# Two-sequence transformer trunk with gated recurrence, attention and feed-forward layers

A Trainium2 kernel in Tile, and a series of changes to it. Each change is traced through the code, then its result is given.

The kernel keeps 768 tokens as six blocks of 128 and runs feed-forward, gated-recurrence (`hgrn`) and attention (`swa`) layers over them. Large products use seven sub-products on sums and differences of quarter blocks, and their fp32 operands are split into a high and a low F32R part so that three TensorE matmuls stand for one. In `hgrn`, generators are interleaved: `weave` steps the scan of one head and draws pieces of `feed`, which holds the projections of the later heads and then the gate projection of `tok_quad`. ScalarE and VectorE evacuate PSUM; most activations live in one "big" tag of 21 SBUF slots. Tile accesses, taken in the order of the code, give the dependencies between the engines.

## The inputs

The reference program's inputs, by name, type and shape:

~~~text
x_prompt: float32 [1, 512, 1024]
x_sample: float32 [1, 256, 1024]
norm_g: float32 [2, 3, 1024]
final_norm_g: float32 [1024]
ffn_w1: float32 [2, 2, 1024, 5632]
ffn_w2: float32 [2, 2, 2816, 1024]
hg_w_in: float32 [1, 1024, 5120]
hg_w_o: float32 [1, 1024, 1024]
hg_g_norm: float32 [1, 1024]
hg_lb: float32 [2, 2, 1024]
sw_w_qkv: float32 [1, 1024, 1536]
sw_w_o: float32 [1, 1024, 1024]
sw_sinks: float32 [1, 16]
na_w_qkv: float32 [0, 1024, 3072]
na_w_o: float32 [0, 1024, 1024]
na_rpb: float32 [0, 16, 15, 31]
~~~

## The kernel

This version passes the check below. Parts that the changes do not touch are left out, as marked.

~~~python
import itertools
import math
from contextlib import ExitStack, nullcontext
import concourse.bass as bass
import concourse.tile as tile
from concourse import mybir
from concourse._compat import with_exitstack
F32 = mybir.dt.float32
F32R = mybir.dt.float32r
U8 = mybir.dt.uint8
AF = mybir.ActivationFunctionType
ALU = mybir.AluOpType
AX = mybir.AxisListType
P = 128
D = 1024
DFF = 2816
NC = D // P
NF = DFF // P
TA, TB = 512, 256
T = TA + TB
NBLK = T // P
EPS = 1e-6
HEADS = 8
LEVELS = 7
KV = 4
GQ = 4
HD = 64
RD = 16
NEG = -3.0e38
SEQS = ((0, TA), (TA, TB))
H = T // 2
HB = H // P
PLAIN = 2
GROUPS = (NF - PLAIN) // 4
WBUFS = 8
RAWBUFS = 4
SLOTS = 21
RING = 1024
PACKED = 1
UP = ("p1", "p7", "p2", "p5", "p4", "p6", "p3")
TOK = ("p1", "p2", "p7", "p6", "p5", "p4", "p3")
LEAD = ((0, 0), (0, 3), (0, 4), (1, 0))
DOWN = ("p1", "p2", "p5", "p4", "p7", "p6", "p3")
FACTOR = {"p1": "b00", "p2": "b10", "p3": "b11", "p4": "t4", "p5": "t1", "p6": "t2", "p7": "t3"}
class Trunk:
    def __init__(self, ctx, tc, consts):
        self.tc, self.nc = tc, tc.nc
        pool = lambda name, **kw: ctx.enter_context(tc.tile_pool(name=name, bufs=1, **kw))
# ... lines 49 to 60 left out
    def name(self, s):
        self.uid += 1
        return f"{s}_{self.uid}"
    def ps(self, n=512):
        t = self.pp.tile([P, 512], F32, tag="ps", name=self.name("ps"), bufs=8)
        return t[:, :n]
    def tmp(self, n, dt=F32):
        tag, bufs, size = ("tA", 8, TA) if n > TB else ("tB", 2, TB)
        t = self.tp.tile([P, size], dt, tag=tag, name=self.name(tag), bufs=bufs)
        return t[:, :n]
    def big(self, shape, dt=F32):
        return self.ap.tile(shape, dt, tag="big", name=self.name("big"), bufs=SLOTS)
    def stat(self, n, bufs=16):
        t = self.sp.tile([P, 8], F32, tag="stat", name=self.name("stat"), bufs=bufs)
        return t[:, :n]
    def xt(self):
        return self.xp.tile([P, D], F32, tag="x", name=self.name("x"), bufs=NBLK)
    def pairs(self, tiles):
        return [[(t[:, 0, lo : lo + n], t[:, 1, lo : lo + n]) for t in tiles] for lo, n in SEQS]
    def setup(self, consts):
# ... lines 81 to 83 left out
        self.eps = cp.tile([P, 1], F32, name="eps")
# ... lines 85 to 89 left out
        self.identr = cp.tile([P, P], F32R, name="ident_r")
# ... lines 91 to 100 left out
        self.cols = cp.tile([P, n], F32, name="cols")
        nc.vector.tensor_copy(self.cols, pt)
    def load_tables(self):
        nc, cp = self.nc, self.cp
        sinks = self.consts[5]
        self.nsinks = cp.tile([P, KV * GQ], F32, name="nsinks")
        nc.scalar.dma_start(self.nsinks, sinks.partition_broadcast(P))
        nc.gpsimd.tensor_scalar(self.nsinks, self.nsinks, -1.0, 1.0, ALU.mult, ALU.mult)
    def load_masks(self):
        raw = self.big([P, LEVELS + 1, P])
        self.masks = self.tp.tile([P, LEVELS + 1, P], U8, tag="tB", name=self.name("masks"), bufs=2)
        self.nc.scalar.dma_start(raw, self.consts[1])
        self.nc.gpsimd.tensor_copy(self.masks, raw)
    def load_bands(self):
        t = self.big([P, 8 * RD + 3 * P])
        self.rope = t[:, : 8 * RD].rearrange("p (b i d) -> p b i d", i=2, d=RD)
        self.nc.scalar.dma_start(self.rope, self.consts[2])
        self.band = t[:, 8 * RD :]
        self.nc.scalar.dma_start(self.band, self.consts[3])
    def plan(self, key, src, shape):
        self.queue.append((key, (src,), shape, None))
    def plan_quad(self, key, srcs, shape, order):
        self.queue.append((key, srcs, shape, order))
    def into(self, out, src):
        self.nc.gpsimd.dma_start(out, src, accum_op=ALU.add)
    def load_next(self):
# ... lines 127 to 131 left out
        for src in srcs:
            t = self.wp.tile([P, 1024], F32, tag="wr", name=self.name("wr"), bufs=RAWBUFS)
# ... lines 134 to 143 left out
    def wtile(self):
        return self.wp.tile([P, 1024], F32R, tag="w", name=self.name("w"), bufs=WBUFS)
    def plain_steps(self, key, raw, shape):
        def go():
            n = shape[0] * shape[1]
            hi, lo = (self.wtile()[:, :n].rearrange("p (a b) -> p a b", a=shape[0]) for _ in range(2))
            self.nc.scalar.copy(hi, raw)
            self.nc.vector.tensor_sub(lo, raw, hi.bitcast(F32))
            self.staged[key] = (hi, lo, 2)
        return [(2, go)]
    def quad_steps(self, key, raws, srcs, order):
# ... lines 155 to 164 left out
        for i, src in enumerate(three):
            t = self.wp.tile([P, 512], F32, tag="s3", name=self.name("s3"), bufs=2)
# ... lines 167 to 169 left out
        self.into(a21, a22)
        def split(name, srcs, eng=None):
            if up:
                w = self.wtile()
                hi, lo = w[:, :512], w[:, 512:]
            else:
                hi, lo = self.wtile(), self.wtile()
            n = srcs[0].shape[-1]
            for i, src in enumerate(srcs):
                h, l = (t[:, i * n : (i + 1) * n] for t in (hi, lo))
                nc.scalar.copy(h, src)
                (eng or nc.vector).tensor_sub(l, src, h.bitcast(F32))
            view = lambda t: t.rearrange("p (a b) -> p a b", a=4 if up else 2)
            self.staged[(*key, name)] = (view(hi), view(lo), 1 if up else 2)
# ... lines 184 to 188 left out
        def step(name):
            if name in before:
                pin(add[before[name]]())
            split(name, own[name], nc.gpsimd if up and name == "p5" else None)
            if name in behind:
                pin(add[behind[name]]())
        return [(1 if up else 2, lambda name=name: step(name)) for name in order]
    def tok_steps(self, key, srcs):
        nc = self.nc
        flat = lambda t: t.rearrange("p a b -> p (a b)")
        def fetch(src):
            t = self.wp.tile([P, 1024], F32, tag="wr", name=self.name("wr"), bufs=RAWBUFS)
            nc.sync.dma_start(t.rearrange("p (a b) -> p a b", a=2), src[0])
            parts = [[t], [self.tmp(512), self.tmp(512)]]
            for a, t in enumerate(parts[1]):
                self.last_load = nc.sync.dma_start(t, src[1][:, a, :])
            return parts
        a11, a12, a21, a22 = (fetch(src) for src in srcs)
        more = self.big([P, 2, 512])
        s3 = [
            [self.wp.tile([P, 512], F32, tag="s3", name=self.name("s3"), bufs=2) for _ in range(2)],
# ... lines 210 to 244 left out
    def take(self, key):
        while key not in self.staged:
            self.stage_next()
        return self.staged[key][:2]
    def release(self, key):
        self.held -= self.staged.pop(key)[2]
    def done(self, key):
        self.release(key)
        self.ahead()
    def ahead(self):
        while self.queue or self.loaded:
            if not self.loaded:
                self.load_next()
            if self.held + self.loaded[0][1][0][0] > WBUFS:
                return
            self.stage_next()
    def later(self, *steps):
        self.deferred += steps
    def run_later(self, n=1):
        for _ in range(min(n, len(self.deferred))):
            self.deferred.pop(0)()
    def mm3(self, out, a, b, first, last):
        nc = self.nc
        nc.tensor.matmul(out, a[0], b[0], start=first, stop=False)
        nc.tensor.matmul(out, a[0], b[1], start=False, stop=False)
        nc.tensor.matmul(out, a[1], b[0], start=False, stop=last)
    def split(self, src, hi, lo):
        self.nc.scalar.copy(hi, src)
        self.nc.vector.tensor_sub(lo, src, hi.bitcast(F32))
    def load_x(self, srcs):
        nc = self.nc
        self.x = [None] * NBLK
        last = None
        blocks = [srcs[s][lo : lo + P, :] for s, (_, n) in enumerate(SEQS) for lo in range(0, n, P)]
        for b, src in enumerate(blocks):
            self.x[b] = self.xt()
            with self.tc.issue_after(last) if last else nullcontext():
                last = nc.sync.dma_start(self.x[b], src).ins
            if b == HB - 1:
# ... lines 284 to 286 left out
                last = self.last_load.ins
        order = None
        for b in range(HB):
            with self.tc.issue_after(order) if order else nullcontext():
# ... lines 291 to 296 left out
        self.load_tables()
        def rest():
            for b in range(HB, NBLK):
                self.norm_block(b)
            for part in range(2):
                for kp in range(2):
                    self.block(part, 0, 0)
                    o = self.ops[(f"b{part}0", kp)].bitcast(F32)
                    nc.vector.tensor_add(self.tn[(part, 0)][:, kp], o[:, :, 0, :], o[:, :, 1, :])
        self.later(rest, lambda: self.turn(1, 0, 0), lambda: self.turn(1, 1, 0), self.sums)
    def norm_block(self, b, vector=False):
        nc = self.nc
        xn, r = self.big([P, D]), self.stat(1)
        if vector:
            nc.vector.tensor_tensor_reduce(xn, self.x[b], self.x[b], 1.0, 0.0, ALU.mult, ALU.add, r)
        else:
            nc.scalar.activation(xn, self.x[b], AF.Square, accum_out=r)
        last = nc.scalar.activation(r, r, AF.Sqrt, bias=self.eps, scale=1.0 / D).ins
        nc.vector.reciprocal(r, r)
        nc.vector.tensor_scalar(xn, self.x[b], r, None, ALU.mult)
        self.xn[b] = xn
        return last
    def turn(self, half, part, row, first=False):
        nc = self.nc
        feeds_ffn = row != 4
        if half == 0 and part == 0:
            if feeds_ffn:
                self.h = None
                self.ops = {}
                self.tn = {}
            else:
                self.h = [self.big([P, 2, T], F32R) for _ in range(NC)]
        for m in range(4 * part, 4 * part + 4):
            pt = self.ps(H)
            for i in range(HB):
                src = self.xn[HB * half + i][:, m * P : (m + 1) * P]
                nc.tensor.transpose(pt[:, i * P : (i + 1) * P], src, self.ident)
            g = self.cols[:, row * NC + m : row * NC + m + 1]
            if first:
                name, kp = f"b{part}{half}", m % 4 // 2
                if (name, kp) not in self.ops:
                    self.ops[(name, kp)] = self.big([P, 2, 2, H], F32R)
                hi, lo = self.operand(name, m % 4)
                nc.scalar.activation(hi, pt, AF.Copy, scale=g)
                nc.vector.scalar_tensor_tensor(lo, pt, g, hi.bitcast(F32), ALU.mult, ALU.subtract)
                continue
            if feeds_ffn:
                nc.scalar.activation(self.block(part, half, m % 4), pt, AF.Copy, scale=g)
                continue
            hi, lo = (self.h[m][:, i, half * H : (half + 1) * H] for i in range(2))
            nc.scalar.activation(hi, pt, AF.Copy, scale=g)
            nc.vector.scalar_tensor_tensor(lo, pt, g, hi.bitcast(F32), ALU.mult, ALU.subtract)
        if feeds_ffn and not first:
            for kp in range(2):
                self.put(f"b{part}{half}", kp, self.tn[(part, half)][:, kp])
    def block(self, part, half, k):
        if (part, half) not in self.tn:
            self.tn[(part, half)] = self.big([P, 2, 2, H])
        return self.tn[(part, half)][:, k // 2, k % 2, :]
    def put(self, name, kp, src):
        t = self.ops[(name, kp)] = self.big([P, 2, 2, H], F32R)
        self.split(src, t[:, :, 0, :], t[:, :, 1, :])
    def operand(self, name, k, ops=None):
        t = (ops or self.ops)[(name, k // 2)]
        return t[:, k % 2, 0, :], t[:, k % 2, 1, :]
    def mix(self, b11, b12, b21, b22, put):
        sub = self.nc.vector.tensor_sub
        sub(b22, b12, b22)
        sub(b12, b11, b12)
        put("t1", b12)
        sub(b11, b11, b22)
        sub(b21, b21, b11)
        put("t4", b21)
        put("t3", b22)
        put("t2", b11)
    def sums(self):
        for kp in range(2):
            tiles = (self.tn[(i // 2, i % 2)][:, kp] for i in range(4))
            self.mix(*tiles, lambda name, src: self.put(name, kp, src))
    def spill_factors(self):
        self.kept = {}
        for name in ("t3", "t2", "t1", "t4"):
            for kp in range(2):
                t = self.kept[(name, kp)] = self.dp.tile([P, 4 * H], F32, name=self.name("kept"))
                self.nc.gpsimd.dma_start(t, self.ops[(name, kp)].bitcast(F32).rearrange("p a b c -> p (a b c)"))
    def reload_factor(self, name):
        for kp in range(2):
            t = self.ops[(name, kp)] = self.big([P, 2, 2, H], F32R)
            self.nc.sync.dma_start(t.bitcast(F32).rearrange("p a b c -> p (a b c)"), self.kept[(name, kp)])
    xn = [None] * NBLK
    def after_block(self, b, row):
        if row is None:
            self.final_block(b)
            return
        self.norm_block(b)
        if b % HB < HB - 1:
            return
        half = b // HB
        self.later(lambda: self.turn(half, 0, row), lambda: self.turn(half, 1, row))
        if half and row != 4:
            self.later(self.sums)
    def plan_ffn(self, tag, w1, w2):
        def up(i):
            gate, up = (w1[:, c * P : (c + 1) * P] for c in (i, NF + i))
            if i < PLAIN:
                self.plan((tag, i, 0), gate, (NC, P))
                self.plan((tag, i, 1), up, (NC, P))
            else:
                self.plan_quad((tag, i), (gate, up), (NC, P), UP)
# ... lines 406 to 415 left out
    def up_plain(self, tag, j, half):
        pss = []
        for c in range(2):
            wh, wl = self.take((tag, j, c))
            ps = self.ps(H)
            for k in range(NC):
                b = self.operand(f"b{k // 4}{half}", k % 4)
                self.mm3(ps, (wh[:, k, :], wl[:, k, :]), b, k == 0, k == NC - 1)
                if half == 0 and k in (((), (2, 6)), ((3, 7), (3, 7)))[j][c]:
                    self.run_later()
            if half:
                self.done((tag, j, c))
            pss.append(ps)
        t = self.tmp(H)
        self.nc.scalar.activation(t, pss[0], AF.Silu)
        self.nc.vector.tensor_mul(t, t, pss[1])
        return t
    def product(self, key, name, src, ps, first, last):
        wh, wl = self.take((*key, name))
        for k in range(4):
            a, b = (wh[:, k, :], wl[:, k, :]), self.operand(src, k)
            for i, (x, y) in enumerate(((0, 0), (0, 1), (1, 0))):
                self.nc.tensor.matmul(
                    ps,
                    a[x],
                    b[y],
                    start=first and k == 0 and i == 0,
                    stop=k == 3 and i == 2,
                    skip_group_check=True,
                )
        self.release((*key, name))
    def up_pair(self, tag, j):
# ... lines 448 to 451 left out
        p = lambda name, ps, first, last: self.product(key, name, FACTOR[name], ps, first, last)
        p("p1", a, True, False)
        nc.scalar.copy(v, a)
        self.ahead()
        p("p7", c, True, False)
        nc.scalar.copy(w, c)
        self.ahead()
        p("p2", a, False, True)
        nc.scalar.activation(a, a, AF.Silu)
        self.ahead()
# ... lines 462 to 516 left out
    def add_x(self, x, ps, c):
        if c == 1.0:
            self.nc.vector.tensor_add(x, ps, x)
        else:
            self.nc.vector.scalar_tensor_tensor(x, ps, c, x, ALU.mult, ALU.add)
    def ffn(self, tag, next_row):
        for g in range(GROUPS):
            hid = {}
            def put(name, src, kp):
                if name not in hid:
                    hid[name] = self.big([P, 2, 2, H], F32R)
                self.split(src, hid[name][:, kp, 0, :], hid[name][:, kp, 1, :])
            def gather(ts, kp):
                self.mix(ts[0], ts[1], ts[2], ts[3], lambda name, src: put(name, src, kp))
# ... lines 531 to 561 left out
        def add(b, k, hid):
            sl = slice(b * P, (b + 1) * P)
            for c in range(2):
                wh, wl = self.take((tag, "last", c))
                if k == 0:
                    banks[(b, c)] = self.ps()
                w = wh[:, k, :], wl[:, k, :]
                self.mm3(banks[(b, c)], (hid[:, 0, sl], hid[:, 1, sl]), w, k == 0, k == 1)
                if b == NBLK - 1 and k:
                    self.done((tag, "last", c))
# ... lines 572 to 579 left out
    def spill_x(self):
        self.spill = self.dp.tile([NBLK, P, D], F32, name=self.name("spill"))
        for b in range(NBLK):
            self.nc.scalar.dma_start(self.spill[b], self.x[b])
        self.x = [None] * NBLK
    def reload_x(self, blocks=range(NBLK)):
        for b in blocks:
            self.x[b] = self.xt()
            self.nc.scalar.dma_start(self.x[b], self.spill[b])
    def plan_tok(self, tag, w, c0):
        for i in range(4):
            self.plan((tag, i), w[i * 256 : (i + 1) * 256, c0 : c0 + 512], (2, 512))
# ... lines 592 to 620 left out
    @staticmethod
    def weave(main, feed, pieces, steps=LEVELS + 1):
        used = 0
        for i, _ in enumerate(main):
            while used * steps < (i + 1) * pieces:
                used += 1
                next(feed, None)
    @staticmethod
    def drain(it):
        for _ in it:
            pass
    def lower_bounds(self, row0):
        nc = self.nc
        a = self.cols[:, row0 : row0 + 32].rearrange("p (d l h) -> p d l h", d=2, l=2)
        buf = self.cp.tile([P, 6, 2, HEADS], F32, name="lb_buf")
# ... lines 636 to 644 left out
        nc.vector.tensor_sub(lb, e0, e0)
        nc.vector.tensor_scalar(om, lb, -1.0, 1.0, ALU.mult, ALU.add)
        self.lb, self.om_lb = lb, om
    def tok_quad(self, key, evac):
        nc = self.nc
        banks, used = {}, []
        for name in TOK:
            ws = [self.take((*key, name, kp)) for kp in range(2)]
            chain = {"p2": "p1", "p4": "p5", "p3": "p7"}.get(name, name)
            for i in range(HB):
                if name == chain:
# ... lines 656 to 658 left out
                for k in range(4):
                    h, l = self.operand(FACTOR[name], k)
                    wh, wl = (t[:, k % 2, :] for t in ws[k // 2])
                    for q, (x, y) in enumerate(((h, wh), (h, wl), (l, wh))):
                        nc.tensor.matmul(
                            ps,
                            x[:, sl],
                            y,
                            start=name == chain and k == 0 and q == 0,
                            stop=k == 3 and q == 2,
                            skip_group_check=True,
                        )
                    if k == 1:
                        if used and i:
                            self.done(used.pop(0))
                        yield name, i, 0
                evac(name, i, ps)
                if i == HB - 1:
                    used += [(*key, name, kp) for kp in range(2)]
                if i == HB - 1 or (used and not i):
                    self.done(used.pop(0))
                yield name, i, 1
        for k in used:
            self.done(k)
    def hgrn_chunk(self, h, hd, c0, halves):
        key = ("hgrn", h, c0)
        wh, wl = self.take(key)
        if c0 == 0:
            if "qk" not in hd:
                hd["qk"] = self.big([P, 2, T])
            dst, func = hd["qk"][:, 0, :], AF.Copy
        else:
            if "f" not in hd:
                hd["f"] = self.big([P, 2, T])
            dst, func = hd["f"][:, 4 - c0, :], AF.Sigmoid
        for half in halves:
            ps = self.ps(H)
            for kk in range(NC):
                b = self.operand(f"b{kk // 4}{half}", kk % 4)
                self.mm3(ps, (wh[:, kk, :], wl[:, kk, :]), b, kk == 0, kk == NC - 1)
                if kk in (2, 5):
                    yield
            self.nc.scalar.activation(dst[:, half * H : (half + 1) * H], ps, func)
            if half:
                self.done(key)
            yield
    def hgrn_gates(self, h, hd):
        nc = self.nc
        qs, kd, f = hd["qk"][:, 0, :], hd["qk"][:, 1, :], hd["f"]
        q, k = (self.big([P, 2, T]) for _ in range(2))
        for d in range(2):
            fd, j = f[:, 1 - d, :], slice(h, h + 1)
            nc.vector.tensor_scalar(fd, fd, self.om_lb[:, d, j], self.lb[:, d, j], ALU.mult, ALU.add)
            nc.scalar.activation(k[:, d, :], fd, AF.Identity, bias=1.0, scale=-1.0)
            nc.vector.tensor_mul(q[:, 1 - d, :], qs, fd)
        nc.vector.tensor_add(kd, k[:, 0, :], k[:, 1, :])
        hd.update(h=h, qs=qs, kd=kd, q=q, k=k)
    def halves(self, t, l, par, d):
        return t[:, d, :].rearrange("p (b g j) -> p b g j", g=2, j=1 << l)[:, :, par, :]
    def scan_scores(self, pss, lhs, rhs):
        nc = self.nc
        for b in range(NBLK):
            s, i = (0, b) if b < 4 else (1, b - 4)
            nc.tensor.matmul(pss[s][:, i * P : (i + 1) * P], lhs(b), rhs(b), start=True, stop=True)
    def hgrn_scan(self, hd, v):
        nc = self.nc
        h, qs, kd, f, q, k = (hd[n] for n in ("h", "qs", "kd", "f", "q", "k"))
        ka = self.big([P, 2, T])
        kop, A = ka[:, 0, :], ka[:, 1, :]
        totals = self.big([P, 2, T])
        blk = lambda t, b: t[:, b * P : (b + 1) * P]
        def put(level, pss):
            for s, (off, n) in enumerate(SEQS):
                dst = A[:, off : off + n]
                if level == 0:
                    nc.vector.tensor_copy(dst, pss[s])
                    continue
                nb = n // P
                m = self.masks[:, level, :].unsqueeze(1).to_broadcast([P, nb, P])
                r = lambda t: t.rearrange("p (b j) -> p b j", b=nb)
                nc.vector.copy_predicated(r(dst), m, r(pss[s]))
        def picked(t, J):
            return bass.AP(t.tensor, t.offset, [list(t.ap[0]), [2 * J, T // (2 * J)], [T + J, 2], [1, J]])
        def packed(t, J):
            return t.rearrange("p (b g j) -> p b g j", g=2, j=J)
        tot, base = f, 0
        for l in range(LEVELS):
            c, J = T >> l, 1 << l
            nc.scalar.copy(packed(kop, J), picked(k, J))
            if J <= PACKED:
                qop = self.big([P, T])
                nc.scalar.copy(packed(qop, J), picked(q, J))
            def rhs(b):
                if J <= PACKED:
                    return blk(qop, b)
                return bass.AP(
                    q.tensor, q.offset + b * P, [list(q.ap[0]), [2 * J, P // (2 * J)], [T + J, 2], [1, J]]
                )
            pss = [self.ps(n) for _, n in SEQS]
            self.scan_scores(pss, lambda b: blk(kop, b), rhs)
            put(l, pss)
            if l == 0:
                pss = [self.ps(n) for _, n in SEQS]
                self.scan_scores(pss, lambda b: blk(kd, b), lambda b: blk(qs, b))
                put(LEVELS, pss)
            part = [list(q.ap[0])]
            both = bass.AP(q.tensor, q.offset, part + [[T + J, 2], [2 * J, c // 2], [1, J]])
            t = bass.AP(tot.tensor, tot.offset + base + 1, [list(tot.ap[0]), [T - 1, 2], [2, c // 2], [0, J]])
            nc.vector.tensor_mul(both, both, t)
# ... lines 768 to 780 left out
        S = self.big([P, 12, P])
        squares = kT[:, 8:, :], S[:, 8:10, :]
        for half in range(2):
            pt = self.ps()
            for i in range(4):
                d, b = order[half * 4 + i]
                nc.tensor.transpose(pt[:, i * P : (i + 1) * P], blk(k[:, d, :], b), self.ident)
            nc.scalar.copy(kT[:, half * 4 : half * 4 + 4, :], pt.rearrange("p (a b) -> p a b", a=4))
        vb = lambda b: v[b][:, h * P : (h + 1) * P]
        pds = []
# ... lines 791 to 796 left out
        state = {}
        for d, steps in ((0, ((0, None), (1, 0), (2, 1), (4, None))), (1, ((3, None), (2, 3), (1, 2), (5, None)))):
            for b, prev in steps:
                i = order.index((d, b))
                ds = pds[d][:, (i % 4) * P : (i % 4 + 1) * P]
                if prev is None:
                    nc.scalar.copy(S[:, i, :], ds)
                else:
                    dec = totals[:, 1 - d, base + b : base + b + 1]
                    nc.vector.scalar_tensor_tensor(S[:, i, :], S[:, order.index((d, prev)), :], dec, ds, ALU.mult, ALU.add)
                state[(d, b)] = S[:, i, :]
        yield
        pos = [self.ps(n) for _, n in SEQS]
        for b in range(NBLK):
            s, i = (0, b) if b < 4 else (1, b - 4)
            o = pos[s][:, i * P : (i + 1) * P]
            terms = [(blk(A, b), vb(b))]
            if (0, b - 1) in state and b != 4:
                terms.append((blk(q[:, F, :], b), state[(0, b - 1)]))
            if (1, b + 1) in state and b != 3:
                terms.append((blk(q[:, Bk, :], b), state[(1, b + 1)]))
            for j, (l_, r_) in enumerate(terms):
                nc.tensor.matmul(o, l_, r_, start=(j == 0), stop=(j == len(terms) - 1))
        for s, (off, n) in enumerate(SEQS):
# ... lines 821 to 823 left out
            for b in range(nb):
                nc.scalar.copy(vb(off // P + b), pos[s][:, b * P : (b + 1) * P])
            nc.vector.tensor_reduce(
                self.hss[:, h, off // P : off // P + nb], sq, AX.X, ALU.add
            )
    def plan_hgrn(self, w_in, w_o):
        def chunk(h, c):
            lo = c * D + h * P
            self.plan(("hgrn", h, c), w_in[:, lo : lo + P], (NC, P))
        for h, c in LEAD:
            chunk(h, c)
        def quad(key, lo):
            rows = w_in[:, lo : lo + D].rearrange("(k m a p) c -> k m p a c", k=2, m=2, p=P)
            srcs = [[rows[k][m][:, :, c * 512 : (c + 1) * 512] for m in range(2)] for c in range(2) for k in range(2)]
            self.plan_quad(key, srcs, None, TOK)
# ... lines 839 to 844 left out
        self.plan_out("hg_o", w_o, True)
    def plan_out(self, tag, w_o, by_cols=False):
        for one in range(2):
            for two in range(2):
                half, c = (two, one) if by_cols else (one, two)
                for i in range(2):
                    lo = half * 512 + i * 256
                    self.plan((tag, half, c, i), w_o[lo : lo + 256, c * 512 : (c + 1) * 512], (2, 512))
    def plan_swa(self, w_qkv, w_o):
        for tag, c in (("kv", D), ("q0", 0), ("q1", 512)):
            self.plan_tok(tag, w_qkv, c)
        self.plan_out("sw_o", w_o)
    def hgrn(self, lb_row, gn_row, next_row):
# ... lines 858 to 861 left out
        self.hss = self.cp.tile([P, HEADS, NBLK], F32, name="hss")
        heads = [{} for _ in range(HEADS)]
        for half in range(2):
            for n, (h, c) in enumerate(LEAD):
                for i, _ in enumerate(self.hgrn_chunk(h, heads[h], c, (half,))):
                    if half == 0 and n and i != 1:
                        self.run_later()
            self.run_later(len(self.deferred))
        vs = {}
        def vtile(b):
            if b not in vs:
                vs[b] = self.xt()
            return vs[b]
        cols = lambda b, c: vtile(b)[:, c * 512 : (c + 1) * 512]
        def evac_v(name, i, ps):
            x11, x12, x21, x22 = cols(i, 0), cols(HB + i, 0), cols(i, 1), cols(HB + i, 1)
            if name == "p1":
                nc.scalar.activation(x22, ps, AF.Copy, scale=-1.0)
            elif name == "p2":
                nc.scalar.copy(x11, ps)
            elif name == "p4":
                nc.vector.tensor_add(x21, ps, x22)
            elif name == "p3":
                nc.vector.tensor_sub(x12, ps, x22)
            elif name == "p5":
                nc.vector.tensor_sub(x22, x22, ps)
            else:
                nc.vector.tensor_add(x22, ps, x22)
        self.spill_factors()
        for at in self.tok_quad(("v",), evac_v):
            if at == ("p6", HB - 1, 1):
                self.load_masks()
                self.hgrn_gates(0, heads[0])
        scan = lambda hd: self.hgrn_scan(hd, vs)
        def stream():
            for h in range(1, HEADS):
                for c in (0, 3, 4):
                    if (h, c) not in LEAD:
                        yield from self.hgrn_chunk(h, heads[h], c, range(2))
                self.hgrn_gates(h, heads[h])
        rs = self.cp.tile([P, HEADS, NBLK], F32, name="hrs")
        def rstds(part):
            r = rs[:, part * 4 : part * 4 + 4, :]
            nc.scalar.activation(r, self.hss[:, part * 4 : part * 4 + 4, :], AF.Sqrt, bias=self.eps, scale=1.0 / P)
            nc.vector.reciprocal(r, r)
        wide = lambda: self.big([P, HB, 512])
        gq = {}
        def evac_g(name, i, ps):
            if name == "p1":
                if i == 0:
                    gq["x22"] = wide()
                nc.scalar.activation(gq["x22"][:, i], ps, AF.Copy, scale=-1.0)
                return
            if name == "p2":
                if i == 0:
                    gq["x11"] = wide()
                nc.scalar.activation(gq["x11"][:, i], ps, AF.Silu)
                return
            x22 = gq["x22"][:, i]
            if name == "p5":
                nc.vector.tensor_sub(x22, x22, ps)
                if i == 0:
                    gq["s22"] = wide()
                nc.scalar.activation(gq["s22"][:, i], x22, AF.Silu)
                gated(1, 1, i)
            elif name in ("p4", "p3"):
                q = "x21" if name == "p4" else "x12"
                if i == 0:
                    gq[q] = wide()
                t = gq[q][:, i]
                if name == "p4":
                    nc.vector.tensor_add(t, ps, x22)
                else:
                    nc.vector.tensor_sub(t, ps, x22)
                nc.scalar.activation(t, t, AF.Silu)
                gated(int(name == "p3"), int(name == "p4"), i)
            else:
                nc.vector.tensor_add(x22, ps, x22)
        def gated(half, part, i):
            b = half * HB + i
            sg = gq["s22" if half and part else f"x{part + 1}{half + 1}"][:, i]
            u = vs[b][:, part * 512 : (part + 1) * 512]
            nc.vector.tensor_mul(u, u, sg)
        def scaled(part, blocks):
            for b in blocks:
                for h in range(4 * part, 4 * part + 4):
                    u = vs[b][:, h * P : (h + 1) * P]
                    nc.scalar.activation(u, u, AF.Copy, scale=rs[:, h, b : b + 1])
        uT = [None] * HEADS
        def turned(half, part):
            for h in range(4 * part, 4 * part + 4):
                if half == 0:
                    uT[h] = self.big([P, 2, T], F32R)
                pt = self.ps(H)
                for i in range(HB):
                    src = vs[half * HB + i][:, h * P : (h + 1) * P]
                    nc.tensor.transpose(pt[:, i * P : (i + 1) * P], src, self.ident)
                gn = self.cols[:, gn_row + h : gn_row + h + 1]
                hi, lo = (uT[h][:, i, half * H : (half + 1) * H] for i in range(2))
                nc.scalar.activation(hi, pt, AF.Copy, scale=gn)
                nc.vector.scalar_tensor_tensor(lo, pt, gn, hi.bitcast(F32), ALU.mult, ALU.subtract)
        def gate():
            need = {"p1": "t3", "p2": "t2", "p7": "t1", "p6": "t4"}
            for at in self.tok_quad(("g",), evac_g):
                if at[1:] == (HB - 1, 1) and at[0] in need:
                    self.reload_factor(need[at[0]])
                yield at
        feed = itertools.chain(stream(), gate())
        for h in range(HEADS - 1):
            self.weave(scan(heads[h]), feed, 16 if h == 0 else 18)
        rstds(0)
        scaled(0, range(NBLK))
        self.weave(scan(heads[-1]), feed, 18)
        rstds(1)
        rest = [*range(HB, NBLK), *range(HB)]
        for i in range(HB):
            gated(0, 0, i)
        for at in feed:
            if rest:
                scaled(1, rest[:1])
                del rest[0]
            if at == ("p5", 1, 0):
                turned(0, 0)
            elif at == ("p3", 1, 0):
                turned(0, 1)
                self.reload_x(range(HB))
        wo = self.out_cols("hg_o", uT, next_row)
        for _ in range(2):
            next(wo)
        turned(1, 1)
        for _ in range(2):
            next(wo)
        turned(1, 0)
        self.reload_x(range(HB, NBLK))
        self.drain(wo)
    def rotate(self, ps, heads, pos, t):
        nc = self.nc
        v = lambda t: t.rearrange("p (h d) -> p h d", d=HD)
        x, tv = v(ps), v(t)
        nc.scalar.copy(tv[:, :, RD:], x[:, :, RD:])
        c, sn = (self.rope[:, pos, i, :].unsqueeze(1) for i in range(2))
        h2 = RD // 2
        nc.vector.tensor_mul(tv[:, :, :RD], x[:, :, :RD], c.to_broadcast([P, heads, RD]))
        rv = self.tmp(heads * RD).rearrange("p (h d) -> p h d", d=RD)
        nc.vector.tensor_mul(rv[:, :, :h2], x[:, :, h2:RD], sn[:, :, :h2].to_broadcast([P, heads, h2]))
        nc.vector.tensor_mul(rv[:, :, h2:], x[:, :, :h2], sn[:, :, h2:].to_broadcast([P, heads, h2]))
        nc.vector.tensor_add(tv[:, :, :RD], tv[:, :, :RD], rv)
    def transpose_r(self, dst, src):
        self.nc.tensor.transpose(dst.bitcast(F32R), src, self.identr)
    def swa(self, next_row):
        nc = self.nc
        self.load_bands()
        self.later(self.spill_x)
        kT = [self.big([P, 2, T], F32R) for _ in range(KV)]
        vv = [self.big([P, 3, KV, P], F32R) for _ in range(2)]
        def put_kv(s, b, ps):
# ... lines 1018 to 1023 left out
            self.split(k.rearrange("p (h d) -> p h d", d=HD), kh[:, :, :HD], kl[:, :, :HD])
            nc.scalar.copy(kh[:, :, HD:], kh[:, :, :HD].bitcast(F32))
            nc.scalar.copy(kl[:, :, HD:], kl[:, :, :HD].bitcast(F32))
            src = ps[:, 256:].rearrange("p (g d) -> p g d", d=HD)
            v = vv[gb // 3][:, gb % 3]
            nc.scalar.copy(v[:, :, :HD], src)
            nc.vector.tensor_sub(v[:, :, HD:], src, v[:, :, :HD].bitcast(F32))
            def rest():
                for g in range(KV):
                    pt = self.ps(256)
                    for i in range(2):
                        self.transpose_r(pt[:, i * P : (i + 1) * P], st[:, g, i, :])
                    nc.scalar.copy(kT[g][:, :, gb * P : (gb + 1) * P], pt.rearrange("p (a b) -> p a b", a=2))
            return rest
        self.drain(self.proj_tok("kv", put_kv))
        qtok = {}
        def put_q(half):
            def f(s, b, ps):
                gb = SEQS[s][0] // P + b
                if half and gb % 3 == 0:
                    hold.append(self.big([P, 3, 512]))
                t = hold[gb // 3][:, gb % 3] if half else self.xt()[:, :512]
                self.rotate(ps, 512 // HD, b, t)
                for gg in range(2):
                    qtok[(s, b, half * 2 + gg)] = t[:, gg * 256 : (gg + 1) * 256]
            hold = []
            return f
        tiles = [None] * NC
        of = {}
        def units(gs):
            def alloc(g):
                if g not in of:
                    of[g] = self.big([P, 2, T])
                return of[g]
# ... lines 1058 to 1062 left out
        def split_out(gs):
            for g in gs:
                for i in range(2):
                    for s, (off, n) in enumerate(SEQS):
# ... lines 1067 to 1070 left out
                        src = of[g][:, i, off : off + n]
                        nc.scalar.copy(hi, src)
                        nc.vector.tensor_sub(lo, src, hi.bitcast(F32))
        q = itertools.chain(self.proj_tok("q0", put_q(0)), self.proj_tok("q1", put_q(1)))
        wo = self.out_proj("sw_o", 0, tiles, None)
        for _ in range(8):
            next(q)
        piece = lambda g: lambda: next(g, None)
        extra = [(i * 5 / 4 - 4, piece(q)) for i in range(16)]
        extra += [(18 + 2 * i, piece(q)) for i in range(25)]
# ... lines 1081 to 1150 left out
    def load_final(self):
        self.g_final = self.big([P, D])
        with self.tc.issue_after(self.last_load.ins):
            self.nc.sync.dma_start(self.g_final, self.out_args[0].partition_broadcast(P))
    def pipeline(self, units, extra):
        events = []
        def at(step, rank, *calls):
            events.append((step, rank, len(events), calls))
        for i, u in enumerate(units):
# ... lines 1160 to 1177 left out
class Unit:
# ... lines 1179 to 1189 left out
    def query(self):
        k = self.k
        q = self.q().rearrange("p (h d) -> p h d", d=HD)
        st = k.wp.tile([P, 512], F32R, tag="s3", name=k.name("s3"), bufs=2)
        self.st = st.rearrange("p (h d) -> p h d", d=P)
        k.split(q, self.st[:, :, :HD], self.st[:, :, HD:])
    def turn(self):
        k, nc = self.k, self.k.nc
        pt = k.ps()
        for i in range(GQ):
            k.transpose_r(pt[:, i * P : (i + 1) * P], self.st[:, i, :])
        self.qT = k.tmp(512, F32R)
        nc.scalar.copy(self.qT, pt)
# ... lines 1203 to 1222 left out
    def exps(self, i):
        p = self.sc[:, i, : self.nk]
        self.k.nc.scalar.activation(
            p, p, AF.Exp, bias=self.nm[:, i : i + 1], scale=-1.0, accum_out=self.den[:, i : i + 1]
        )
    def sink(self):
        nc = self.k.nc
        nc.vector.tensor_sub(self.sk, self.nm, self.k.nsinks[:, self.g * GQ : (self.g + 1) * GQ])
        nc.scalar.activation(self.sk, self.sk, AF.Exp)
    def denominator(self):
        nc = self.k.nc
        den, sk = self.den, self.sk
        nc.vector.tensor_add(den, den, sk)
        nc.vector.reciprocal(den, den)
        for i in range(GQ):
            p = self.sc[:, i, : self.nk]
            nc.gpsimd.tensor_scalar(p, p, den[:, i : i + 1], 1.0, ALU.mult, ALU.mult)
    def probs(self, j):
        k = self.k
        pt = k.ps()
        for i in range(GQ):
            k.nc.tensor.transpose(pt[:, i * P : (i + 1) * P], self.sc[:, i, j * P : (j + 1) * P], k.ident)
        hi, lo = k.tmp(512, F32R), k.tmp(512, F32R)
        k.split(pt, hi, lo)
        self.split[j] = (hi, lo)
    def values(self, j):
        k, nc = self.k, self.k.nc
        if j == 0:
            self.po = k.ps()
        gb = self.off // P + self.k0 + j
        v = self.vv[gb // 3][:, gb % 3, self.g, :]
        hi, lo = self.split[j]
        nc.tensor.matmul(self.po, v, hi, start=(j == 0), stop=False)
        nc.tensor.matmul(self.po, v, lo, start=False, stop=(j == self.nkb - 1))
    def finish(self):
        k, nc = self.k, self.k.nc
        low = k.tmp(512)
        nc.scalar.copy(low[:HD, :], self.po[HD:, :])
        of = self.of()
        lo = self.off + self.b * P
        for par in range(2):
            r = lambda t: t.rearrange("p (c a q) -> p c a q", a=2, q=P)[:, :, par, :]
            nc.vector.tensor_add(of[par * HD : (par + 1) * HD, :, lo : lo + P], r(self.po[:HD, :]), r(low[:HD, :]))
# ... lines 1266 to 1332 left out
_INS = [
# ... lines 1334 to 1347 left out
_OUTS = [((1, TA, D), "float32"), ((1, TB, D), "float32")]
def kernel(**inputs):
# ... lines 1350 to 1358 left out
    for name, a in given.items():
        arrays[f"in_{name}_dram"] = a
        args.append(nc.dram_tensor(f"in_{name}_dram", a.shape, _mybir.dt.from_np(a.dtype), kind="ExternalInput").ap())
    for i, (shape, dtype) in enumerate(_OUTS):
        dt = _mybir.dt.from_np(_np.dtype(dtype))
        args.append(nc.dram_tensor(f"out_{i}_dram", shape, dt, kind="ExternalOutput").ap())
# ... lines 1365 to 1370 left out
~~~

## The check

Each version is built for the chip and then run in the instruction-level simulator with its race detector on. The run must end, and the outputs must be finite and agree with the reference within bounds. A version can fail by a data race (a PSUM bank conflict among them), a semaphore race, a deadlock, NaN or inf, wrong values, a read of memory that it has not written, or a refusal by the build. The simulator fills memory that was never written with NaN and refuses most reads of bytes that still belong to an earlier tile. Tile gives a tile its slot at its first write; tiles of one tag take their slots in the order in which the code first writes them, while other ready work may be reordered; a deadlock over slots is found when the kernel is built.

## Change 1, to the kernel above

~~~diff
--- before.py
+++ after.py
@@ -971,11 +971,9 @@
             self.weave(scan(heads[h]), feed, 16 if h == 0 else 18)
         rstds(0)
         scaled(0, range(NBLK))
-        self.weave(scan(heads[-1]), feed, 18)
+        self.weave(scan(heads[-1]), feed, 20)
         rstds(1)
         rest = [*range(HB, NBLK), *range(HB)]
-        for i in range(HB):
-            gated(0, 0, i)
         for at in feed:
             if rest:
                 scaled(1, rest[:1])
~~~

The change lets the last `weave` in `hgrn` draw 20 pieces of `feed` instead of 18, and removes the loop that called `gated(0, 0, i)` after `rstds(1)`. Two things are to be checked: whether the two extra pieces find free "big" slots for what they allocate beside the last scan's tiles, and whether the first-half, part-0 columns of `vs` are multiplied by `x11` before `turned(0, 0)` reads them.

`stream()` runs 20 chunks (`LEAD` already holds `(1, 0)`) of six yields: 120 pieces. The first seven weaves draw 16 + 6 × 18 = 124, so four come from `gate()`. With 20 more, `gate()` has given 24, six for each of `"p1"`, `"p2"`, `"p7"`, `"p6"`. The extra two are `("p6", 2, 0)` and `("p6", 2, 1)`, whose only "big" tiles are the two of `reload_factor("t4")`. Still to be read are at most `more` of `tok_steps`, four tiles of `b11` and `t1`, `x22`, `x11`, and the head's `qk`, `f`, `q`, `k`, `ka`, `totals`, `kT`, `S`: 15 + 2 = 17 of `SLOTS = 21`. They fit.

`evac_g` calls `gated(1, 1, i)` at `"p5"`, `gated(0, 1, i)` at `"p4"` and `gated(1, 0, i)` at `"p3"`; at `"p2"` it only fills `gq["x11"]`. Half 0, part 0 had one caller, the loop now gone. At `("p5", 1, 0)`, `turned(0, 0)` transposes columns that `scaled` has normalised and nothing has multiplied by `x11`. They belong to the first 384 tokens of the first sequence, whose output comes out wrong.

Verdict: it gives wrong values.

Result: the version gave wrong values.

~~~text
output 0 (1, 512, 1024): relative error 1.008e+00 (under 2e-2 is asked for); farthest at (0, 164, 998): 85.1818618774414 for -53.52846145629883
output 1 (1, 256, 1024): relative error 2.094e-05 (under 2e-2 is asked for); farthest at (0, 187, 957): 60.765159606933594 for 60.77246856689453
~~~

## Change 2, to the kernel above

~~~diff
--- before.py
+++ after.py
@@ -731,7 +731,7 @@
             for s, (off, n) in enumerate(SEQS):
                 dst = A[:, off : off + n]
                 if level == 0:
-                    nc.vector.tensor_copy(dst, pss[s])
+                    nc.scalar.copy(dst, pss[s])
                     continue
                 nb = n // P
                 m = self.masks[:, level, :].unsqueeze(1).to_broadcast([P, nb, P])
@@ -940,13 +940,12 @@
         def gated(half, part, i):
             b = half * HB + i
             sg = gq["s22" if half and part else f"x{part + 1}{half + 1}"][:, i]
-            u = vs[b][:, part * 512 : (part + 1) * 512]
-            nc.vector.tensor_mul(u, u, sg)
-        def scaled(part, blocks):
-            for b in blocks:
-                for h in range(4 * part, 4 * part + 4):
-                    u = vs[b][:, h * P : (h + 1) * P]
-                    nc.scalar.activation(u, u, AF.Copy, scale=rs[:, h, b : b + 1])
+            for j in range(4):
+                h = part * 4 + j
+                u = vs[b][:, h * P : (h + 1) * P]
+                nc.vector.scalar_tensor_tensor(
+                    u, u, rs[:, h, b : b + 1], sg[:, j * P : (j + 1) * P], ALU.mult, ALU.mult
+                )
         uT = [None] * HEADS
         def turned(half, part):
             for h in range(4 * part, 4 * part + 4):
@@ -970,17 +969,12 @@
         for h in range(HEADS - 1):
             self.weave(scan(heads[h]), feed, 16 if h == 0 else 18)
         rstds(0)
-        scaled(0, range(NBLK))
-        self.weave(scan(heads[-1]), feed, 18)
+        self.weave(scan(heads[-1]), feed, 22)
         rstds(1)
-        rest = [*range(HB, NBLK), *range(HB)]
-        for i in range(HB):
-            gated(0, 0, i)
         for at in feed:
-            if rest:
-                scaled(1, rest[:1])
-                del rest[0]
-            if at == ("p5", 1, 0):
+            if at[0] == "p6" and at[2]:
+                gated(0, 0, at[1])
+            elif at == ("p5", 1, 0):
                 turned(0, 0)
             elif at == ("p3", 1, 0):
                 turned(0, 1)
~~~

The change moves the level-0 score copy to the scalar engine, folds the `rs` scaling into `gated`, issues `gated(0, 0, i)` from the `feed` loop at `p6`, and widens the last `weave` to 22. Two things are to be checked: whether `gated(0, 0, i)` runs once for each `i` before `turned(0, 0)`, and whether each `gated` call follows the writes of the `rs` and `vs` columns it reads.

The first seven weaves draw 16 + 6 × 18 = 124 pieces and `stream()` holds 120 (20 chunks of six yields), so `gate()` has given four. With 22 more it has given 26: six each for `"p1"`, `"p2"`, `"p7"`, `"p6"`, then `("p5", 0, 0)` and `("p5", 0, 1)`. The `feed` loop resumes at `("p5", 1, 0)`. Its `at[0] == "p6"` branch never fires, so `gated(0, 0, i)` runs for no `i`, and the first turn already calls `turned(0, 0)`.

That loss would spoil values, but another fault comes earlier. The piece `("p5", 0, 1)` is drawn inside the last `weave`, and before yielding it `tok_quad` calls `evac("p5", 0, ps)`, which ends in `gated(1, 1, 0)`. This now reads `rs[:, h, b : b + 1]` for `h` = 4 to 7 and `b` = 3. `rs` is the tile named `"hrs"`; up to here only `rstds(0)` has written it, rows 0 to 3. `rstds(1)`, the writer of rows 4 to 7, stands after the `weave`, so no dependency can put it before this read. The fused multiply reads memory that nothing has written.

Verdict: it reads memory that it has not written, or goes out of bounds.

Result: the version read memory that it had not written, or went out of bounds.

~~~text
RuntimeError: Attempt to read data for sbuf tensor hrs_5457 (id: 588) accessed memory that's uninitialized
~~~

## Change 3, to the kernel above

~~~diff
--- before.py
+++ after.py
@@ -971,16 +971,16 @@
             self.weave(scan(heads[h]), feed, 16 if h == 0 else 18)
         rstds(0)
         scaled(0, range(NBLK))
-        self.weave(scan(heads[-1]), feed, 18)
+        self.weave(scan(heads[-1]), feed, 20)
         rstds(1)
         rest = [*range(HB, NBLK), *range(HB)]
-        for i in range(HB):
-            gated(0, 0, i)
         for at in feed:
             if rest:
                 scaled(1, rest[:1])
                 del rest[0]
-            if at == ("p5", 1, 0):
+            if at[0] == "p6" and at[2]:
+                gated(0, 0, at[1])
+            elif at == ("p5", 1, 0):
                 turned(0, 0)
             elif at == ("p3", 1, 0):
                 turned(0, 1)
~~~

The change raises the last `weave` in `hgrn` from 18 to 20 pieces and moves the `gated(0, 0, i)` calls from their own loop into a `p6` branch of the `for at in feed` loop. Two things are to be checked: whether `reload_factor("t4")` finds free "big" slots wherever it is now issued, and whether `gated(0, 0, i)` runs once for each `i` before `turned(0, 0)` reads `vs`.

Before the last `weave`, 16 + 6 × 18 = 124 pieces are drawn. `stream()` accounts for 120, being 20 chunks of six yields, so four belong to `gate()`. Twenty more make 24, and `tok_quad` yields six per name: `"p1"`, `"p2"`, `"p7"` and `"p6"` are complete. `reload_factor("t4")`, tied to `("p6", HB - 1, 1)`, is thus issued inside the `weave`. Tiles with later readers are at most `more` of `tok_steps`, `b11` and `t1` (four), `x22`, `x11`, and the head's `qk`, `f`, `q`, `k`, `ka`, `totals`, `kT`, `S`. With the two of `t4` that makes at most 17 of 21 "big" slots, so it finds room.

`for at in feed` starts where the `weave` stopped, at `("p5", 0, 0)`. `weave` discards the pieces it draws, so the loop never sees an `at[0]` equal to `"p6"`. `gated(0, 0, at[1])` stands only in that branch, and `evac_g` calls `gated` for the other three half and part pairs alone: zero calls where three are needed. At `("p5", 1, 0)`, `turned(0, 0)` transposes columns of `vs[0]` to `vs[2]` without the factor `x11`, and the first sequence's output is wrong.

Verdict: it gives wrong values.

Result: the version gave wrong values.

~~~text
output 0 (1, 512, 1024): relative error 1.008e+00 (under 2e-2 is asked for); farthest at (0, 164, 998): 85.1818618774414 for -53.52861022949219
output 1 (1, 256, 1024): relative error 2.174e-05 (under 2e-2 is asked for); farthest at (0, 77, 968): -31.19731903076172 for -31.190340042114258
~~~

## Change 4, to the kernel above

~~~diff
--- before.py
+++ after.py
@@ -353,13 +353,15 @@
         if (part, half) not in self.tn:
             self.tn[(part, half)] = self.big([P, 2, 2, H])
         return self.tn[(part, half)][:, k // 2, k % 2, :]
-    def put(self, name, kp, src):
-        t = self.ops[(name, kp)] = self.big([P, 2, 2, H], F32R)
+    def put(self, name, kp, src, ops=None):
+        if ops is None:
+            ops = self.ops
+        t = ops[(name, kp)] = self.big([P, 2, 2, H], F32R)
         self.split(src, t[:, :, 0, :], t[:, :, 1, :])
     def operand(self, name, k, ops=None):
         t = (ops or self.ops)[(name, k // 2)]
         return t[:, k % 2, 0, :], t[:, k % 2, 1, :]
-    def mix(self, b11, b12, b21, b22, put):
+    def mix(self, b11, b12, b21, b22, put, early=False):
         sub = self.nc.vector.tensor_sub
         sub(b22, b12, b22)
         sub(b12, b11, b12)
@@ -971,7 +973,7 @@
             self.weave(scan(heads[h]), feed, 16 if h == 0 else 18)
         rstds(0)
         scaled(0, range(NBLK))
-        self.weave(scan(heads[-1]), feed, 18)
+        self.weave(scan(heads[-1]), feed, 20)
         rstds(1)
         rest = [*range(HB, NBLK), *range(HB)]
         for i in range(HB):
~~~

The change adds an optional `ops` dictionary to `put` and an `early` parameter to `mix`, and raises the last `weave` in `hgrn` from 18 to 20 pieces. Two things are to be checked: whether every existing caller of `put` still stores its tile in `self.ops`, and whether the `gate()` pieces drawn during the last scan need only "big" slots and `vs` data available by then.

The printed callers of `put`, in `turn` and in the lambda of `sums`, pass a name, `kp` and a source. `ops` is then `None` and becomes `self.ops`; the test is `is None`, so an empty dictionary set up by `turn` causes no other branch. The tile lands in `self.ops[(name, kp)]`, where `operand` looks. `early` in `mix` is read by no line of its body.

`stream()` holds 20 chunks of six pieces, 120, against 16 + 6 × 18 = 124 drawn by the first seven weaves. So 20 more bring `gate()` to 24 pieces, the last being `("p6", 2, 1)`. `evac_g` at `"p6"` only adds into `gq["x22"]`; it reads neither `vs` nor `rs`. The first `gated` call of `evac_g` belongs to `"p5"`, after `rstds(1)`. `reload_factor("t4")` takes two "big" slots while at most `more` of `tok_steps`, `b11`, `t1` (four tiles), `x22`, `x11` and the head's `qk`, `f`, `q`, `k`, `ka`, `totals`, `kT`, `S` await readers: 17 of 21; the earlier reloads reach no more. The loop over `gated(0, 0, i)` still stands ahead of `turned(0, 0)`.

Verdict: it passes the check.

Result: the version passed the check.
